# A change to a kernel

A Trainium2 kernel in raw Bass. Each change is traced through the code before it is run; then its result is given, and at the end why.

## The inputs

From the reference program:

~~~python
D_MODEL = 1024
BATCH = 1
SEQ = 256
DEPTH = 2
ATTN_HEADS = 16
HEAD_DIM = 64
ATTN_WIDTH = ATTN_HEADS * HEAD_DIM
IDX_HEADS = 8
IDX_DIM = 64
IDX_SCALE = (IDX_HEADS ** -0.5) * (IDX_DIM ** -0.5)
TOPK_MAX = 256
Q_BLOCK = 128
ROPE_THETA = 10000.0
D_INNER = 2 * D_MODEL
SSM_HEAD_DIM = 64
SSM_HEADS = D_INNER // SSM_HEAD_DIM
SSM_GROUPS = 4
HEADS_PER_GROUP = SSM_HEADS // SSM_GROUPS
D_STATE = 128
SSM_CONV = 4
SSM_CHUNK = 256
XBC_WIDTH = D_INNER + 2 * SSM_GROUPS * D_STATE
D_FF = 2816
FFN_CONV = 3
EPS = 1e-6
SPLITS = (ATTN_WIDTH, ATTN_WIDTH, ATTN_WIDTH, IDX_HEADS * IDX_DIM, IDX_DIM, IDX_HEADS,
          D_INNER, XBC_WIDTH, SSM_HEADS, D_MODEL, D_MODEL)
IN_WIDTH = sum(SPLITS)
SPLIT_POINTS = tuple(int(v) for v in np.cumsum(SPLITS)[:-1])
MLA_HEADS = 8
MLA_NOPE = 64
MLA_ROPE = 32
MLA_QK = MLA_NOPE + MLA_ROPE
MLA_V = 64
MLA_Q_RANK = 384
MLA_KV_RANK = 256
ROPE_BASE = 10000.0
GLA_HEADS = 4
GLA_DK = 64
GLA_DV = 128
GLA_GATE_RANK = 16
GLA_TAU = 16.0
def setup_inputs(seed=0):
    out = dict(first_inputs(seed))
    for name, value in second_inputs(seed + 1).items():
        if name != "x":
            out[name + "_2"] = value
    return out
def setup_inputs(seed=0):
    import zlib
    import numpy as np
    out = dict(_drawn_inputs(seed))
    spreads = {}
    factors = {'q_norm_g': 6.884,
     'k_norm_g': 6.712,
     'ssm_conv_b': 8.0,
     'd_skip': 3.078,
     'ffn_conv_b': 8.0,
     'norm1_g_2': 3.066,
     'mla_q_norm_g_2': 8.0,
     'mla_kv_norm_g_2': 8.0,
     'mla_q_head_g_2': 8.0,
     'mla_k_head_g_2': 8.0,
     'gla_b_gate_2': 3.114,
     'gla_out_g_2': 6.472,
     's5_lam_re_2': 64.0,
     's5_lam_im_2': 24.192,
     's5_b_re_2': 33.864,
     's5_b_im_2': 34.128,
     's5_c_re_2': 34.016,
     's5_c_im_2': 34.672,
     's5_log_dt_2': 25.488,
     's5_b_glu_2': 62.724,
     'gate_b_2': 8.0,
     'norm2_g_2': 4.225}
    for name, (base, spread) in spreads.items():
        noise = np.random.default_rng([zlib.crc32(name.encode()), seed]).standard_normal(out[name].shape)
        drawn = base * np.exp(spread * noise) if base else spread * noise
        out[name] = __import__('jax').numpy.asarray(drawn.astype(out[name].dtype))
    for name, factor in factors.items():
        out[name] = (out[name] * factor).astype(out[name].dtype)
    return out
~~~

## The kernel

This version passes the check below. Parts that the changes do not touch are left out, as marked.

~~~python
# ... lines 1 to 4 stand in the diff
from concourse import mybir
F32 = mybir.dt.float32
F32R = mybir.dt.float32r
I32 = mybir.dt.int32
ACT = mybir.ActivationFunctionType
ALU = mybir.AluOpType
T = 256
NEG = -1e30
# ... lines 13 to 26 left out
    at, n = {}, 0
# ... lines 28 to 36 left out
    at, n = {}, 0
    for name, k in CONSTS:
        at[name] = (n, k)
# ... lines 40 to 42 left out
    at, n = const_columns()
# ... lines 44 to 77 left out
class Unit:
    def __init__(self, block, parts, src, mode):
        self.block, self.parts, self.src, self.mode = block, parts, src, mode
        self.nk = block[3]
        self.n = sum(m for _, m in block[4])
        self.first = self.last = False
class Group:
# ... lines 85 to 90 stand in the diff
        at, parts = 0, []
        for h, segs in enumerate(halves):
            m = sum(x for _, x in segs)
            parts.append((h, at, m))
            at += m
        return Group(kind, l, gi, [Unit((name, l, 0, KC, tuple(s for g in halves for s in g)), parts, src, "split")])
    units = []
    for k0 in range(0, KC, 8):
        for h, segs in enumerate(halves):
            units.append(Unit((name, l, k0, min(8, KC - k0), tuple(segs)), [(h, 0, sum(m for _, m in segs))], src,
                              "split"))
    return Group(kind, l, gi, units)
def groups_of(kind, l, name, KC, c0, n, src):
    return [split_group(kind, l, gi, name, KC, halves, src) for gi, halves in enumerate(pair_banks(chunks(c0, n)))]
def tokens_group(kind, l, gi, name, parts, width):
    units = []
    for k0, nk, segs in parts:
        m = sum(x for _, x in segs)
        units.append(Unit((name, l, k0, nk, tuple(segs)), [(0, 0, m)], "h", ("tokens", width)))
    return Group(kind, l, gi, units)
def stage_a(l):
# ... lines 112 to 118 left out
    v = [tokens_group("v", l, j, w, [(k0, 4, [(2048 + 256 * j, 256)]) for k0 in (0, 4)], T) for j in range(4)]
# ... lines 120 to 124 left out
    out = groups_of("res", l, "w_out", 8, 0, 8, "m")
# ... lines 126 to 130 left out
def native_group(kind, l, gi, name, KC, halves, src, mode="native"):
    at, parts = 0, []
# ... lines 133 to 136 left out
    return Group(kind, l, gi, [Unit((name, l, 0, KC, tuple(s for g in halves for s in g)), parts, src, mode)])
def stage_c(l):
# ... lines 139 to 145 left out
    gv = [tokens_group("gv", l, j, w, [(k0, 4, [(1184 + 256 * j, 256)]) for k0 in (0, 4)], T) for j in range(2)]
# ... lines 147 to 156 left out
    out = groups_of("res", l, "w_out_2", 8, 0, 8, "m2")
    return (su + cq + ckv + pe + gq + gk + gv + gr[:1] + uq[:2] + gr[1:] + uq[2:] + uk[:2] + g[1][:1] + uk[2:]
            + uv[:1] + g[1][1:2] + uv[1:] + g[1][2:] + b[1] + g[0] + glu + g[2] + b[0] + b[2] + out)
def stage_d(l):
    return groups_of("ff", l, "w_ff1_2", 8, 0, 32, "h") + groups_of("res", l, "w_ff2_2", 32, 0, 8, "f2")
STAGES = [(stage_a, 0), (stage_b, 0), (stage_a, 1), (stage_b, 1), (stage_c, 0), (stage_d, 0), (stage_c, 1),
          (stage_d, 1)]
class Plan:
    def __init__(self):
        self.units, self.groups, self.base, self.stage_of = [], [], [], []
        offset, nsplit, prev = 0, 0, {}
        by_half = {}
        for st, (build, l) in enumerate(STAGES):
            self.base.append(len(self.units))
            first = len(self.groups)
            for g in build(l):
                g.stage = st
                banks = (6, 7, 0, 1, 2, 3) if build in (stage_b, stage_d) else (2, 3) if g.kind == "res" else (0, 1)
                g.bank = banks[(len(self.groups) - first) % len(banks)]
                if g.kind == "cq" and g.gi == 0:
# ... lines 177 to 182 stand in the diff
                    offset += 128 * x.nk * x.n
                    x.split = not (isinstance(x.mode, str) and x.mode.startswith("native"))
                    x.half = None
                    if x.split:
                        x.half = nsplit % NHALF
                        x.half_before = by_half.get(x.half)
                        by_half[x.half] = x.i
                        nsplit += 1
                    self.units.append(x)
                g.units[0].first = g.units[-1].last = True
                g.end = g.units[-1].i
                self.groups.append(g)
        self.base.append(len(self.units))
        self.opens = set(self.base[:8]) | {g.units[0].i for g in self.groups
                                           if g.kind == "res" and g.gi == 0 and g.stage in (0, 2, 4, 6)}
        self.words = offset
        self.ended = {g.end: g for g in self.groups}
# ... lines 200 to 205 stand in the diff
            x.pool = x.split and STAGES[x.stage][0] is stage_c and u in (15, 18, 20, 23)
class Sig:
    def __init__(self, sem):
        self.sem, self.at, self.n, self.counted = sem, {}, 0, False
    def inc(self, *key, by=1):
        self.n += by
        if key:
            assert self.counted == (key in self.at) and (not self.counted or self.at[key] == self.n), key
            self.at[key] = self.n
        return self.sem
# ... lines 216 to 220 left out
    def then_inc(self, *a):
        return self
# ... lines 223 to 230 left out
    def wait_ge(self, *events):
        for sem, value in events:
            if self.seen.get(sem.name, 0) < value:
                self.eng.wait_ge(sem, value)
                self.seen[sem.name] = value
# ... lines 236 to 266 left out
def program(nc, io):
    plan = Plan()
    units = plan.units
    ctx = ExitStack()
    with ctx:
        def sb(name, shape, dt=F32):
            return ctx.enter_context(nc.sbuf_tensor(name, shape, dt))
        def sem(name):
            return ctx.enter_context(nc.semaphore(name))
        sigs = []
        def sig(name):
            sigs.append(Sig(sem(name)))
# ... lines 279 to 281 left out
        XT = sb("XT", [128, 8, T])
# ... lines 283 to 297 left out
        base = int(nc.sbuf_base)
# ... lines 299 to 305 left out
        bank = [ctx.enter_context(nc.psum_tensor(f"bank{i}", [128, 512], F32)) for i in range(8)]
# ... lines 307 to 330 left out
        GA, GM, MS = ar(oGA, 8, T), ar(oGM, 8, T), ar(oMS, 512)
# ... lines 332 to 348 left out
        SU, U = ar(a2["SU"], 4, T), ar(a2["U"], 16, 64)
# ... lines 350 to 377 left out
        unit_done = sig("unit_done")
        hi_done, lo_vector, lo_gpsimd = sig("hi_done"), sig("lo_vector"), sig("lo_gpsimd")
        ev_scalar, ev_vector = sig("bank_scalar"), sig("bank_vector")
        sums_done, norm_scalar, norm_vector = sig("sums_done"), sig("norm_scalar"), sig("norm_vector")
        start_scalar, start_vector = sig("start_scalar"), sig("start_vector")
        out_done = sig("out_done")
        opened = sig("opened")
        FREED_BY_VECTOR = {"su", "xc", "ao", "so", "res", "up", "pe", "b0", "b1", "b2"}
        def bank_free(g):
            engines = [ev_vector, ev_scalar] if g.kind == "pe" else [ev_vector if g.kind in FREED_BY_VECTOR else ev_scalar]
            return [s(*g.key, g.stage) for s in engines]
        def lo_done(x):
            return (lo_gpsimd if x.pool else lo_vector)(x.i)
        def raw_free(x):
            return lo_done(x) if x.split else unit_done(x.i)
        def raw(x):
            return ring[:, x.i % NSLOT, 0:x.nk * x.n]
        def half(tile, x):
            return tile[:, x.half, 0:x.nk * x.n]
# ... lines 397 to 400 left out
        def h_ready(st, c):
            return norm_vector("lo", st, c)
        agenda = {}
        for st, (build, l) in enumerate(STAGES):
            for table, of in ((A_TICKS, stage_a), (C_TICKS, stage_c)):
                if build is of:
                    for name, slots in table.items():
                        for s in slots:
                            agenda.setdefault(plan.base[st] + s, []).append((name, l))
        for l in range(2):
            st = 3 + 2 * l
            for s in S5_TICKS[STAGES[st][0]]:
                agenda.setdefault(plan.base[st] + s, []).append(("s5set", l))
        ada_at = {}
        for n, j in enumerate(range(16, 48)):
            ada_at[plan.base[0] + 30 + 2 * n] = (0, j)
        for j in range(24):
            ada_at[plan.base[1] + 1 + 5 * j // 2] = (1, j)
# ... lines 419 to 432 stand in the diff
            e.dma_start(XT[:, :, :], io["xt"].rearrange("p (a b) -> p a b", b=T)).then_inc(in_xt.inc("in", by=16), 16)
            for j in range(0, 16, 2):
                e.dma_start(ar(1024 * j, 1024), io["wada"][0, j]).then_inc(ada_first[j].inc("in", by=16), 16)
            for x in units:
                if x.i >= NSLOT:
                    p.wait_ge(raw_free(units[x.i - NSLOT]))
# ... lines 439 to 449 stand in the diff
                for i, (a, b) in enumerate(pairs):
                    ins = e.matmul(out, a, b, start=(start and i == 0), stop=(stop and i == len(pairs) - 1))
                return ins
            def sums(c, tile, st, start):
                ins = mm(bank[4][:, 0:T], [(con("ones"), tile)], start=start, stop=(c == 7))
                ins.then_inc(sums_done.inc("sum", st, c), 1)
            def busy(n):
                for i in range(n):
                    mm(bank[5][:, 0:T], [(con("ones"), con("tri0"))])
            def boundary(st):
                if st in LATE:
# ... lines 461 to 469 stand in the diff
                    sums(c, square_tile(c), st, start=(c == 0))
                if st:
                    busy(5)
            def attn(l, L, par):
                kw, c0 = 128 * (par + 1), 128 * par
                p.wait_ge(ev_scalar("iq", l, par, 2 * l))
# ... lines 476 to 501 left out
            def rope_pe(L, l, bi, xq, xk, ones, perm, n):
                yield
                p.wait_ge(L.A("sq", l, bi))
# ... lines 505 to 668 left out
            def norms(l):
                L = LB
                for X, n, key in ((CQ, 3, "cq"), (CKV, 2, "ckv")):
                    yield
                    p.wait_ge(L.A(key + "sq", l))
# ... lines 674 to 678 left out
            def heads(l, par):
# ... lines 680 to 682 left out
                for bi in (par, par + 2):
                    yield
                    p.wait_ge(L.A("sq", m, bi), L.V("pe2", m, bi))
# ... lines 686 to 771 left out
            SOURCE = {"h": (HTH, HTL), "m": (HTH, HTL), "m2": (HTH, HTL), "o": (OTH, OTL), "y": (XCH, XCL),
# ... lines 773 to 801 left out
            def unit(x):
                g = x.group
                b = bank[g.bank]
                if x.split:
                    wh, wl = chunk3(half(WH, x), x), chunk3(half(WL, x), x)
                    p.wait_ge(lo_done(x))
                else:
                    wn = chunk3(raw(x), x)
                    p.wait_ge(weights_in[x.i % NSLOT](x.i))
                if x.first and g.before:
                    p.wait_ge(*bank_free(g.before))
                if x.mode == "split":
                    hi, lo = SOURCE[x.src]
# ... lines 815 to 825 stand in the diff
                    for h, at, m in x.parts:
                        ins = mm(b[0:m, h * T:h * T + T], [(wn[:, k, at:at + m], src[:, k, :]) for k in range(x.nk)])
                elif x.mode == "native tokens":
                    p.wait_ge(chunk_ready(x, 0))
                    for t in range(2):
                        ins = mm(b[:, t * T:t * T + x.n],
                                 [(CKV[:, k, 128 * t:128 * t + 128], wn[:, k, :]) for k in range(x.nk)])
                else:
                    width, k0 = x.mode[1], x.block[2]
                    for t in range(2):
                        tk = slice(128 * t, 128 * t + 128)
                        for k in range(x.nk):
                            p.wait_ge(chunk_ready(x, k0 + k))
                            c = k0 + k
# ... lines 840 to 843 left out
                ins.then_inc(unit_done.inc(x.i), 1)
            def opening(xs):
                hi, lo = SOURCE[xs[0].src]
                for k in range(8):
                    p.wait_ge(chunk_ready(xs[0], k))
                    for x in xs:
                        if k == 0:
                            p.wait_ge(lo_done(x))
                            if x.first and x.group.before:
                                p.wait_ge(*bank_free(x.group.before))
                        h, at, m = x.parts[0]
                        wh, wl = chunk3(half(WH, x), x), chunk3(half(WL, x), x)
                        o = bank[x.group.bank][0:m, h * T:h * T + T]
                        alone = x is xs[2]
                        mm(o, [(wh[:, k, :], hi[:, k, :]), (wh[:, k, :], lo[:, k, :])], start=(k == 0 and x.first),
# ... lines 859 to 861 left out
                        if k == 7:
                            ins.then_inc(unit_done.inc(x.i), 1)
                    if xs[0].stage in RAW and xs[0].src == "h":
# ... lines 865 to 867 left out
                        if k == 3:
                            p.wait_ge(norm_vector("sq", st, 2))
                            sums(5, square_sum, st, start=True)
                            for c in (6, 7):
                                p.wait_ge(norm_scalar("sq", st, c))
# ... lines 873 to 879 left out
            for u in range(len(units) + 1):
                g = plan.ended.get(u - 3)
                if g and g.kind == "res" and g.gi == 2 and g.stage < 7 and g.stage + 1 not in LATE + RAW:
                    p.wait_ge(norm_vector("sq", g.stage + 1, 2))
# ... lines 884 to 886 left out
                if u in plan.base:
                    boundary(plan.base.index(u))
                if u - 4 in plan.base and plan.base.index(u - 4) in LATE:
                    st = plan.base.index(u - 4)
                    p.wait_ge(norm_vector("sq", st, 2))
                    sums(5, square_sum, st, start=True)
                    for c in (6, 7):
                        p.wait_ge(norm_scalar("sq", st, c))
                        sums(c, square_tile(c), st, start=False)
# ... lines 896 to 899 left out
                if u in plan.opens:
                    opening(units[u:u + 3])
                elif u - 1 not in plan.opens and u - 2 not in plan.opens:
                    unit(units[u])
            assert all(next(s, "end") == "end" for s in live.values())
        S5_TILES = [(scr[:, 4, :], scr[:, 5, :], scr[:, 6, :], trig_flat),
                    (scr[:, 4, :], trig_flat, scr[:, 8, :], scr[:, 7, :])]
        def square_tile(c):
            return scr[:, 5 + c // 2 % 2, T * (c % 2):T * (c % 2) + T]
        square_sum = scr[:, 8, 0:T]
        def urgent(g):
            return (g.kind in ("so", "b2") and g.gi == 3) or g.kind == "glu"
        def residual_ready(st, c):
            l = STAGES[st - 1][1]
            return ev_vector("res", l, c // 2, st - 1) if c % 2 else ev_vector("half", l, c // 2, st - 1)
        def norm_tile(c):
            return scr[:, c // 2, T * (c % 2):T * (c % 2) + T]
        LATE = (5, 7)
        RAW = (4, 6)
        rstd = scr[:, 7, 0:T]
# ... lines 920 to 934 stand in the diff
                    e.add_instruction(mybir.InstLoadActFuncSet(name=f"I-{4000000 + table[1]}", act_func_set_id=need,
                                                               ins=[], outs=[]))
                if func is None:
                    return None
                kw = {}
                if bias is not None:
                    kw["bias"] = bias
                if scale is not None:
                    kw["scale"] = scale
                if accum is not None:
                    kw["accum_out"] = accum
                return e.activation(out, a, func, **kw)
            def hi(x):
                p.wait_ge(weights_in[x.i % NSLOT](x.i))
                if x.half_before is not None:
                    p.wait_ge(unit_done(x.half_before))
                act(half(WH, x), raw(x), ACT.Copy).then_inc(hi_done.inc(x.i), 1)
            def rsqrt(out, src, n, S, *key, rows_=128):
                act(out, src, ACT.Ln, scale=1.0 / n, bias=con("eps", rows_=rows_)).then_inc(S.inc(), 1)
                p.wait_ge(S.now())
                act(out, out, ACT.Exp, scale=-0.5).then_inc(S.inc(*key), 1)
            def raw_high(st, c):
# ... lines 957 to 962 stand in the diff
                    p.wait_ge(unit_done(plan.closing[st - 1].end))
                    for c in range(8):
                        p.wait_ge(residual_ready(st, c))
                        act(HTH[:, c, :], XT[:, c, :], ACT.Identity, scale=col("norm2_g_2", l, c)).then_inc(
                            norm_scalar.inc("hi", st, c), 1)
                    p.wait_ge(norm_vector("sq", st, 1))
                    for c in (6, 7):
                        act(square_tile(c), XT[:, c, :], ACT.Square).then_inc(norm_scalar.inc("sq", st, c), 1)
                    return
                act(None, None, None)
# ... lines 973 to 985 stand in the diff
                p.wait_ge(sums_done("sum", st, 7), in_cst("in"))
                rsqrt(rstd, bank[4][:, 0:T], 1024, norm_scalar, "rs", st)
                if ab:
                    p.wait_ge(ada_vec("part", l, 2 * (st % 2)))
                for c in range(8):
                    p.wait_ge(norm_vector("t", st, c))
                    if st in RAW:
                        p.wait_ge(opened("chunk", st, c) if c < 7 else unit_done(plan.base[st] + 2))
# ... lines 994 to 997 left out
                    ins.then_inc(norm_scalar.inc("hi", st, c), 1)
            def evac(g, s):
                k, l, gi = g.key
                ps, st = bank[g.bank], g.stage
# ... lines 1002 to 1004 left out
                if s == 0:
                    p.wait_ge(unit_done(g.end))
                if s == 0 and k in plain:
                    dst, how = plain[k]
                    if how == "pair":
                        ins = act(dst[:, 2 * gi:2 * gi + 2, :], v2(ps[:, :]), ACT.Copy)
                    else:
                        ins = act(dst[:, :, 256 * gi:256 * gi + 256], v2(ps[:, :]), ACT.Copy)
                    ins.then_inc(ev_scalar.inc(k, l, gi, st), 1)
                elif s == 0 and k == "ik":
                    act(scr[0:40, 4, 0:T], ps[64:104, 0:T], ACT.Copy).then_inc(ev_scalar.inc("dt", l, gi, st), 1)
                    act(IK[0:64, :], ps[0:64, 0:T], ACT.Copy)
                    act(IK[64:128, :], ps[0:64, 0:T], ACT.Copy).then_inc(ev_scalar.inc(k, l, gi, st), 1)
# ... lines 1018 to 1022 left out
                elif s == 2 and k == "xc":
                    p.wait_ge(ev_vector("xc", l, gi, st))
                    x = XC[:, 2 * gi:2 * gi + 2, :]
                    act(x, x, ACT.Silu).then_inc(ev_scalar.inc("silu", l, gi), 1)
                elif s == 0 and k in ("ga", "gm"):
                    dst = (GA if k == "ga" else GM)[:, 2 * gi:2 * gi + 2, :]
                    act(dst, v2(ps[:, :]), ACT.Tanh, scale=0.5).then_inc(ev_scalar.inc(k, l, gi, st), 1)
                elif s == 0 and k == "z":
                    if gi >= 2:
                        p.wait_ge(ev_vector("z", l, gi - 2))
                    act(scr[:, 7 + gi % 2, :], ps[:, :], ACT.Silu).then_inc(ev_scalar.inc(k, l, gi, st), 1)
# ... lines 1034 to 1037 left out
                elif s == 1 and k == "res" and gi < 3 and st < 7:
                    p.wait_ge(residual_ready(st + 1, 2 * gi + 1))
                    if gi == 2:
                        p.wait_ge(norm_vector("sq", st + 1, 0))
                    act(scr[:, 5 + gi % 2, :], flat(XT[:, 2 * gi:2 * gi + 2, :]), ACT.Square).then_inc(
# ... lines 1043 to 1046 left out
                elif k == "up":
# ... lines 1048 to 1055 left out
                    elif s == 1:
                        p.wait_ge(ev_vector("up", l, gi, st))
                        act(t[:, T:512], t[:, T:512], ACT.Silu).then_inc(ev_scalar.inc("gated", l, gi), 1)
# ... lines 1059 to 1067 left out
                elif s == 0 and k == "gr":
                    act(GR[:, 2 * gi:2 * gi + 2, :], v2(ps[:, :]), ACT.Silu).then_inc(ev_scalar.inc(k, l, gi, st), 1)
# ... lines 1070 to 1076 left out
                elif s == 0 and k == "pe":
                    act(glr, ps[0:16, 0:T], ACT.Copy).then_inc(ev_scalar.inc("glr", l, gi, st), 1)
                    act(PE2, ps[64:96, 0:T], ACT.Square).then_inc(ev_scalar.inc(k, l, gi, st), 1)
                elif s == 0 and k in ("g0", "g1", "g2"):
                    br = int(k[1])
                    p.wait_ge(norm_vector("hg", l))
# ... lines 1083 to 1107 left out
                elif s == 0 and k == "ff":
                    if gi >= 5:
                        p.wait_ge(ev_vector("ff2lo", l, gi - 5))
                    act(scr[:, gi % 5, :], ps[:, :], ACT.Relu).then_inc(ev_scalar.inc(k, l, gi, st), 1)
# ... lines 1112 to 1115 left out
            def rope_act(L, m, bi, xq, xk, n, width, ready):
                p.wait_ge(*ready)
                act(L.s[0][0:n, :], xq, ACT.Square).then_inc(L.A.inc(), 1)
                act(L.s[1][0:n, :], xk, ACT.Square).then_inc(L.A.inc("sq", m, bi), 1)
# ... lines 1120 to 1171 left out
            def ssd(l):
# ... lines 1173 to 1175 left out
                act(ea, rows[:, 64 + 32 * l:96 + 32 * l], ACT.Exp).then_inc(L.A.inc(), 1)
                p.wait_ge(L.A.now())
                act(tmp, tmp, ACT.Exp, scale=-1.0).then_inc(L.A.inc("exp", l), 1)
                yield
                p.wait_ge(L.V("one", l))
                act(adt, tmq, ACT.Ln).then_inc(L.A.inc("log", l), 1)
# ... lines 1182 to 1230 left out
            def gla(l):
# ... lines 1232 to 1239 left out
                act(L.s[1], L.s[1], ACT.Exp, scale=-1.0).then_inc(L.A.inc(), 1)
                p.wait_ge(L.A.now())
                act(L.s[1], L.s[1], ACT.Ln, bias=1.0).then_inc(L.A.inc("log", l), 1)
# ... lines 1243 to 1245 left out
                act(KT, BC, ACT.Exp, scale=-1.0).then_inc(L.A.inc("eb", l), 1)
                yield
                p.wait_ge(L.V("bd", l))
                act(L.s[1], L.s[1], ACT.Exp).then_inc(L.A.inc("kend", l), 1)
# ... lines 1250 to 1253 left out
                for h in range(5):
                    if h < 4:
# ... lines 1256 to 1261 left out
                        act(s, OG[:, h, :], ACT.Square).then_inc(L.A.inc("osq", l, h), 1)
# ... lines 1263 to 1271 left out
            def norms(l):
                L = LB
                for X, n, key in ((CQ, 3, "cq"), (CKV, 2, "ckv")):
# ... lines 1275 to 1280 left out
                    ins.then_inc(L.A.inc(key + "sq", l), 1)
# ... lines 1282 to 1285 left out
            def heads(l, par):
                L, m, st = (LB, LA)[par], 4 + l, 4 + 2 * l
                for bi in (par, par + 2):
                    p.wait_ge(ev_scalar("q2", l, bi, st), ev_scalar("k2", l, bi, st))
                    p.wait_ge((L.V("oglo", l, 1) if par else L.V("ckv", l)) if bi == par else L.V("k", m, par))
                    act(L.s[0][0:96, :], ar(a2["QH"] + 512 * bi, 512, p1=96), ACT.Square).then_inc(L.A.inc(), 1)
                    act(L.s[1][0:64, :], ar(a2["KH"] + 512 * bi, 512, p1=64), ACT.Square).then_inc(
# ... lines 1293 to 1295 left out
                    for i in (1, 0):
                        act(L.s[i], L.b[i][:, :], ACT.Ln, scale=1.0 / 96, bias=con("eps")).then_inc(L.A.inc(), 1)
                    p.wait_ge(L.A.now())
                    for i in (1, 0):
                        act(L.s[i], L.s[i], ACT.Exp, scale=-0.5).then_inc(L.A.inc("rs", m, bi, i), 1)
# ... lines 1301 to 1309 left out
            def s5set(l):
# ... lines 1311 to 1313 left out
                act(step, col("s5_log_dt_2", l, 0, 16), ACT.Exp).then_inc(L.A.inc("step", l), 1)
# ... lines 1315 to 1322 left out
                p.wait_ge(L.V("half", l))
                act(cs, tm, ACT.Sin).then_inc(L.A.inc("cos", l), 1)
                for i in range(29):
                    yield
            def s5(l):
# ... lines 1328 to 1345 left out
                def out(h, r, b):
                    p.wait_ge(L.P("y5", l, h))
                    for j in range(4):
                        dst = SU[32 * r:32 * r + 32, :, :].rearrange("p c (k j) -> p c k j", j=4)[:, :, :, j]
                        ins = act(dst, v2(b[32 * j:32 * j + 32, 256 * (r % 2):256 * (r % 2) + 256], 4), ACT.Copy)
                    ins.then_inc(L.A.inc(*(("y5", l, h) if r % 2 else ())), 1)
                def tanh(cp):
                    p.wait_ge(L.V("gelu", l, cp))
                    act(L.s[cp], L.s[cp], ACT.Tanh, scale=float(np.sqrt(2 / np.pi))).then_inc(L.A.inc("tanh", l, cp), 1)
# ... lines 1355 to 1416 left out
            e.dma_start(cols[:, 0:NCOL], io["cols"]).then_inc(in_cols.inc("in", by=16), 16)
            e.dma_start(posi, io["pos"].partition_broadcast(128)).then_inc(in_pos.inc("in", by=16), 16)
            e.dma_start(silc, io["crow"].partition_broadcast(128)).then_inc(in_c.inc("in", by=16), 16)
            for j in range(1, 16, 2):
                e.dma_start(ar(1024 * j, 1024), io["wada"][0, j]).then_inc(ada_first[j].inc("in", by=16), 16)
            e.dma_start(rows[:, :], io["rows"].partition_broadcast(128)).then_inc(in_rows.inc("in", by=16), 16)
            p.wait_ge(in_c("in"))
            act(silc, silc, ACT.Silu).then_inc(start_scalar.inc("c"), 1)
            x, y = scr[:, 4, 0:T], scr[:, 4, T:512]
            p.wait_ge(start_vector("angle"))
            act(trig[:, 1, :], x, ACT.Sin).then_inc(start_scalar.inc(), 1)
            act(y, x, ACT.Abs).then_inc(start_scalar.inc("abs"), 1)
            p.wait_ge(start_vector("half"))
            act(trig[:, 0, :], y, ACT.Sin).then_inc(start_scalar.inc("trig"), 1)
# ... lines 1431 to 1434 left out
            for u in range(len(units) + 1):
                if u == 0:
                    for x in units[0:3]:
                        hi(x)
                if u < len(units) and u in plan.base:
                    boundary(plan.base.index(u))
                g, early = plan.ended.get(u - 1), None
                if g and urgent(g):
                    early = plan.ended.get(u - 2) if g.kind == "b2" else None
                    if early:
                        evac(early, 1)
                    evac(g, 0)
                    evac(g, 1)
                if u + 3 < len(units) and units[u + 3].split and not (u in plan.base and plan.base.index(u) in RAW):
                    hi(units[u + 3])
                for s in range(3):
# ... lines 1451 to 1456 stand in the diff
                    next(live[key])
            assert all(next(s, "end") == "end" for s in live.values())
        def vector_program(e):
            p = Prog(e)
            def serial(ins, S, *key):
                ins.then_inc(S.inc(*key), 1)
                p.wait_ge(S.now())
            def lo(x):
# ... lines 1465 to 1477 stand in the diff
                    elif st in (1, 3):
                        ins = e.scalar_tensor_tensor(x, y, mod[:, l, 40 + c:41 + c], x, ALU.mult, ALU.add)
                    elif st in (4, 6):
                        ins = e.scalar_tensor_tensor(x, y, 0.5, x, ALU.mult, ALU.add)
                    else:
                        p.wait_ge(norm_vector("factor", st))
                        serial(e.tensor_tensor(scaled[h], y, rstd, ALU.mult), ev_vector)
                        ins = e.tensor_tensor(x, scaled[h], x, ALU.add)
                    ins.then_inc(ev_vector.inc("res" if h else "half", l, g.gi, st), 1)
            def raw_low(st, l, c):
                p.wait_ge(norm_scalar("hi", st, c))
                e.scalar_tensor_tensor(HTL[:, c, :], XT[:, c, :], col("norm2_g_2", l, c), HTH[:, c, :].bitcast(F32),
                                       ALU.mult, ALU.subtract).then_inc(norm_vector.inc("lo", st, c), 1)
            def raw_low_of(name, st, c):
                p.wait_ge(norm_scalar("rawhi", st, c))
                e.scalar_tensor_tensor(HTL[:, c, :], XT[:, c, :], col(name, STAGES[st][1], c),
                                       HTH[:, c, :].bitcast(F32), ALU.mult, ALU.subtract).then_inc(
                                           norm_vector.inc("rawlo", st, c), 1)
            def factor(st):
                p.wait_ge(sums_done("sum", st, 7))
                serial(e.tensor_scalar(rstd, bank[4][:, 0:T], 1.0 / 1024, 1e-6, ALU.mult, ALU.add), norm_vector)
                e.reciprocal(rstd, rstd).then_inc(norm_vector.inc("factor", st), 1)
            def boundary(st):
                if st in LATE:
# ... lines 1502 to 1513 stand in the diff
                if st == 0:
                    p.wait_ge(in_xt("in"), in_cols("in"))
                if st < 4:
                    p.wait_ge(ada_vec("part", l, 2 * (st % 2)))
                if st in RAW:
                    raw_low_of("norm1_g_2", st, 6)
                    raw_low_of("norm1_g_2", st, 7)
                    lo(units[plan.base[st] + 3])
                p.wait_ge(norm_scalar("rs", st))
                def low(c):
                    p.wait_ge(norm_scalar("hi", st, c))
# ... lines 1525 to 1530 left out
                    ins.then_inc(norm_vector.inc("lo", st, c), 1)
                for c in range(8):
# ... lines 1533 to 1536 left out
                    e.scalar_tensor_tensor(norm_tile(c), XT[:, c, :], gain, rstd, ALU.mult, ALU.mult).then_inc(
                        norm_vector.inc("t", st, c), 1)
# ... lines 1539 to 1542 left out
                if st in (4, 6):
                    e.tensor_scalar(hg, col("gate_b_2", l, 0, 24), 0.5, None, ALU.mult).then_inc(norm_vector.inc(), 1)
                    e.tensor_scalar(hglu, col("s5_b_glu_2", l, 0, 4), 0.5, None, ALU.mult).then_inc(
                        norm_vector.inc("hg", l), 1)
            def conv(name, ntap, l, cs, outs, ps, ready, g):
# ... lines 1548 to 1560 left out
            def evac(g, s):
                k, l, gi = g.key
                ps, st = bank[g.bank], g.stage
                c2 = slice(2 * gi, 2 * gi + 2)
                if s == 0:
                    p.wait_ge(unit_done(g.end))
                if s == 0 and k == "su":
                    p.wait_ge(norm_scalar("rs", st))
# ... lines 1569 to 1585 left out
                elif s == 0 and k == "ao":
                    p.wait_ge(ev_scalar("ga", l, gi, st))
                    d = GA[:, c2, :]
                    e.scalar_tensor_tensor(d, d, 1.0, v2(ps[:, :]), ALU.add, ALU.mult).then_inc(
# ... lines 1590 to 1601 left out
                elif s == 1 and k == "res" and st < 7:
                    p.wait_ge(norm_scalar("sq", st + 1, 2 * gi + 1))
# ... lines 1604 to 1606 left out
                    else:
                        p.wait_ge(norm_vector("sq", st + 1, gi - 1))
                        serial(e.tensor_tensor(square_sum, square_sum, t[:, 0:T], ALU.add), norm_vector)
                        ins = e.tensor_tensor(square_sum, square_sum, t[:, T:512], ALU.add)
                    ins.then_inc(norm_vector.inc("sq", st + 1, gi), 1)
# ... lines 1612 to 1629 left out
                elif s == 0 and k == "b1":
                    p.wait_ge(ev_scalar("g1", l, gi, st), LA.V("og", l, 3))
                    e.scalar_tensor_tensor(MG[:, c2, :], GX[:, c2, :], 1.0, v2(ps[:, :]), ALU.add, ALU.mult).then_inc(
# ... lines 1633 to 1928 left out
            def heads(l, par):
                L, m = (LB, LA)[par], 4 + l
                for bi in (par, par + 2):
# ... lines 1932 to 1935 left out
                    p.wait_ge(L.A("sq", m, bi))
# ... lines 1937 to 1963 left out
            def s5set(l):
# ... lines 1965 to 1977 left out
                e.tensor_scalar(tm, tm, -1.0, float(np.pi / 2), ALU.mult, ALU.add).then_inc(V.inc("half", l), 1)
# ... lines 1979 to 2060 left out
            def s5(l):
# ... lines 2062 to 2070 left out
                def kernel_():
# ... lines 2072 to 2077 left out
                    own = v2(trig_flat[96:128, :], 16)
# ... lines 2079 to 2081 left out
                def table(i, h):
                    return ar(a2["TAB"] + 1024 * i + 512 * h, 512)
                def back_turn(h):
                    a0, a1, a2_, a3 = S5_TILES[h]
                    p.wait_ge(L.P("in", l, h))
                    e.tensor_tensor(a0, g_re, table(0, h), ALU.mult).then_inc(V.inc(), 1)
                    serial(e.tensor_tensor(a1, g_im, table(1, h), ALU.mult), V)
                    e.tensor_tensor(a0, a0, a1, ALU.add).then_inc(V.inc(), 1)
                    e.tensor_tensor(a2_, g_re, table(1, h), ALU.mult).then_inc(V.inc(), 1)
# ... lines 2091 to 2102 left out
                def turn(h):
                    a0, a1, a2_, a3 = S5_TILES[h]
                    p.wait_ge(V.now())
                    e.tensor_tensor(a1, a2_, table(0, h), ALU.mult).then_inc(V.inc(), 1)
                    serial(e.tensor_tensor(a3, a0, table(1, h), ALU.mult), V)
                    e.tensor_tensor(a1, a1, a3, ALU.subtract).then_inc(V.inc(), 1)
                    e.tensor_tensor(a2_, a2_, table(1, h), ALU.mult).then_inc(V.inc(), 1)
                    serial(e.tensor_tensor(a0, a0, table(0, h), ALU.mult), V)
                    serial(e.tensor_tensor(a2_, a2_, a0, ALU.add), V, "states", l, h)
                def out(r):
                    p.wait_ge(L.P("y5", l, 1))
                    for j in range(4):
                        dst = SU[32 * r:32 * r + 32, :, :].rearrange("p c (k j) -> p c k j", j=4)[:, :, :, j]
# ... lines 2116 to 2187 left out
                e.tensor_copy(KH[64:128, 0, :], LB.b[0][64:128, 0:T]).then_inc(LB.V.inc("key", l), 1)
                yield
            def ada(l, j, tile, ready):
                p.wait_ge(ready, start_scalar("c"))
                e.tensor_tensor_reduce(tile, tile, silc, 1.0, 0.0, ALU.mult, ALU.add, mod[:, l, j:j + 1]).then_inc(
                    ada_vec.inc("sum", l, j), 1)
                part = {15: 0, 23: 1, 47: 2}.get(j)
                if part is not None:
# ... lines 2196 to 2218 left out
            e.tensor_scalar(y, y, -1.0, float(np.pi / 2), ALU.mult, ALU.add).then_inc(start_vector.inc("half"), 1)
            for j in range(16):
                ada(0, j, ar(1024 * j, 1024), ada_first[j]("in"))
            live = {}
            for u in range(len(units) + 1):
                if u == 0:
                    for x in units[0:3]:
# ... lines 2226 to 2231 stand in the diff
                if g and urgent(g):
                    early = plan.ended.get(u - 2) if g.kind == "b2" else None
                    evac(g, 0)
                    if early:
                        evac(early, 1)
                    evac(g, 1)
                for v in (() if u in plan.opens else (u + 2, u + 3) if u + 1 in plan.opens else (u + 2,)):
                    if v - 3 in plan.base and plan.base.index(v - 3) in RAW:
                        continue
                    if v < len(units) and units[v].split and not units[v].pool:
                        lo(units[v])
                for s in range(3):
                    g = plan.ended.get(u - 1 - s)
                    if g and not urgent(g) and not (g.kind == "res" and g.gi == 3) and not (g is early and s == 1):
                        evac(g, s)
                if u - 3 in ada_at:
                    l, j = ada_at[u - 3]
                    ada(l, j, adabuf[ada_order.index((l, j)) % 2], ada_in[ada_order.index((l, j)) % 2](l, j))
# ... lines 2250 to 2253 left out
            assert all(next(s, "end") == "end" for s in live.values())
        def gpsimd_program(e):
# ... lines 2256 to 2269 left out
            for u in range(len(units)):
                if u + 3 < len(units) and units[u + 3].pool:
                    x = units[u + 3]
                    p.wait_ge(hi_done(x.i))
                    e.tensor_tensor(half(WL, x), raw(x), half(WH, x).bitcast(F32), ALU.subtract).then_inc(
                        lo_gpsimd.inc(x.i), 1)
                if u in ada_at:
                    n = ada_order.index(ada_at[u])
                    p.wait_ge(unit_done(u - 1))
                    if n > 1:
                        p.wait_ge(ada_vec("sum", *ada_order[n - 2]))
                    l, j = ada_at[u]
                    e.dma_start(adabuf[n % 2], io["wada"][l, j]).then_inc(ada_in[n % 2].inc(l, j, by=16), 16)
                for l in range(2):
                    at = u - plan.base[3 + 2 * l]
                    if at == 2:
                        p.wait_ge(h_ready(3 + 2 * l, 7))
                        e.dma_start(ar(a2["C0"], 512), io["s5"][l, 0]).then_inc(s5_in.inc(by=16), 16)
                        e.dma_start(ar(a2["U"], 512), io["s5"][l, 1]).then_inc(s5_in.inc(l, by=16), 16)
                        e.dma_start(wgate, io["wgate"][l]).then_inc(wgate_in.inc(l, by=16), 16)
# ... lines 2290 to 2296 left out
                    if at == 0:
                        p.wait_ge(unit_done(plan.base[4 + 2 * l] - 1))
# ... lines 2299 to 2350 left out
    at, n = vec_columns()
# ... lines 2352 to 2360 left out
    for name, l, k0, nk, segs in blocks:
# ... lines 2362 to 2383 left out
    at, n = vec_columns()
# ... lines 2385 to 2400 left out
~~~

## The check

Each version is built for the chip and then run in the instruction-level simulator with its race detector on. The run must end, and the outputs must be finite and agree with the reference within bounds. A version can fail by a data race, a semaphore race, a deadlock, NaN or inf, wrong values, a read of memory that it has not written, or a refusal by the build. The simulator fills memory that was never written with NaN and refuses most reads of bytes that still belong to an earlier tile. The race detector takes semaphore waits and drains, with what follows from them, as order. Queue order serves between TensorE's matmuls and transposes, except in the row-tile case below; on another engine it does not order a compute instruction's write after an earlier compute instruction's read, whatever the distance. It also counts as data races, when nothing orders them, two engines on one PSUM bank and 32-partition quadrant, reads included; two matmuls from different row tiles of one tiling mode into one bank and quadrant; and two Pool instructions in which different Q7 cores both read or both write the same 16 partitions, the cores being counted from each operand's start partition. A wait on an engine's compute instruction covers its earlier compute instructions. Most reads of SBUF or PSUM bytes last written under another tensor's name are refused, padding included.

## Change 1, to the kernel above

~~~diff
--- before.py
+++ after.py
@@ -1,4 +1,3 @@
-import itertools
 from contextlib import ExitStack
 import numpy as np
 import concourse.bass as bass
@@ -85,6 +84,7 @@
     def __init__(self, kind, l, gi, units):
         self.kind, self.l, self.gi, self.units = kind, l, gi, units
         self.key = (kind, l, gi)
+        self.apart = None
 def split_group(kind, l, gi, name, KC, halves, src, cross=False):
     per = sum(m for segs in halves for _, m in segs)
     if KC * per <= SLOT:
@@ -177,6 +177,8 @@
                     g.bank = 5
                 g.before = prev.get(g.bank)
                 prev[g.bank] = g
+                if g.kind == "res" and g.gi == 3:
+                    prev[self.groups[-1].bank] = g
                 for x in g.units:
                     x.group, x.stage, x.i = g, st, len(self.units)
                     x.offset = offset
@@ -200,6 +202,8 @@
         for st in range(8):
             [g for g in self.groups if g.stage == st][-1].closing = True
         self.closing = [[g for g in self.groups if g.stage == st][-1] for st in range(8)]
+        for g in self.closing:
+            g.apart = self.groups[self.groups.index(g) - 1]
         for x in self.units:
             b = self.base[x.stage + 1] - self.base[x.stage]
             u = x.i - self.base[x.stage]
@@ -419,14 +423,8 @@
         for n, j in enumerate(range(24, 48)):
             ada_at[plan.base[2] + 32 + 5 * n // 2] = (1, j)
         ada_order = [ada_at[u] for u in sorted(ada_at)]
-        TABLES = {0: (ACT.Exp, ACT.Tanh), 6: (ACT.Exp, ACT.Ln), 18: (ACT.Silu, ACT.Tanh, ACT.Sin)}
-        looked_up = []
-        def act_set(loaded, at):
-            ahead = looked_up[at:at + 200]
-            if not ahead or loaded in TABLES and ahead[0] in TABLES[loaded]:
-                return loaded
-            return max((t for t in TABLES if ahead[0] in TABLES[t]), key=lambda t: len(
-                list(itertools.takewhile(lambda f: f in TABLES[t], ahead))))
+        def act_set(x):
+            return 6 if x in (ACT.Ln, ACT.Exp, None) else 18 if x in (ACT.Silu, ACT.Tanh, ACT.Sin) else None
         def sync_program(e):
             p = Prog(e)
             e.dma_start(cst[:, :], io["cst"]).then_inc(in_cst.inc("in", by=16), 16)
@@ -439,11 +437,14 @@
                 src = io["w"][x.offset:x.offset + 128 * x.nk * x.n].rearrange("(p f) -> p f", p=128)
                 e.dma_start(raw(x), src).then_inc(weights_in[x.i % NSLOT].inc(x.i, by=16), 16)
             dst = io["out"].rearrange("p (a b) -> p a b", b=T)
-            for gi in range(4):
+            for gi in range(3):
                 p.wait_ge(ev_vector("res", 1, gi, 7))
                 e.dma_start(dst[:, 2 * gi:2 * gi + 2, :], XT[:, 2 * gi:2 * gi + 2, :]).then_inc(
                     out_done.inc("out", gi, by=16), 16)
-            p.wait_ge(out_done("out", 3))
+            for c, key in ((6, "half"), (7, "res")):
+                p.wait_ge(ev_vector(key, 1, 3, 7))
+                e.dma_start(dst[:, c, :], XT[:, c, :]).then_inc(out_done.inc("out", c, by=16), 16)
+            p.wait_ge(out_done("out", 7))
         def tensor_program(e):
             p = Prog(e)
             def mm(out, pairs, start=True, stop=True):
@@ -461,9 +462,9 @@
                     busy(2)
                 if st in LATE or st in RAW:
                     return
-                if st:
-                    busy(2)
                 for c in (range(8) if st == 0 else (6, 7)):
+                    if c == 7 and st:
+                        busy(2)
                     p.wait_ge(norm_scalar("sq", st, c))
                     if c == 0:
                         p.wait_ge(in_cst("in"))
@@ -815,11 +816,15 @@
                     k0, KC = x.block[2], g.units[-1].block[2] + g.units[-1].nk
                     for h, at, m in x.parts:
                         o = b[0:m, h * T:h * T + T]
+                        if g.apart and h:
+                            o = bank[g.apart.bank][0:m, T:512]
+                            p.wait_ge(*bank_free(g.apart))
+                        own = KC <= 8 or g.apart
                         for k in range(x.nk):
                             p.wait_ge(chunk_ready(x, k0 + k))
                             a, z = wh[:, k, at:at + m], wl[:, k, at:at + m]
-                            mm(o, [(a, hi[:, k0 + k, :]), (a, lo[:, k0 + k, :])], start=(k0 + k == 0 and (h == 0 or KC <= 8)), stop=False)
-                            ins = mm(o, [(z, hi[:, k0 + k, :])], start=False, stop=(k0 + k == KC - 1 and (x.last or KC <= 8)))
+                            mm(o, [(a, hi[:, k0 + k, :]), (a, lo[:, k0 + k, :])], start=bool(k0 + k == 0 and (h == 0 or own)), stop=False)
+                            ins = mm(o, [(z, hi[:, k0 + k, :])], start=False, stop=bool(k0 + k == KC - 1 and (x.last or own)))
                 elif x.mode == "native":
                     src = CQ if x.src == "cq" else CKV
                     p.wait_ge(chunk_ready(x, 0))
@@ -920,15 +925,9 @@
         scaled = [scr[:, 7 + h, T:512] for h in range(2)]
         def scalar_program(e):
             p = Prog(e)
-            table = [None, 0, 0]
-            counting = not looked_up
+            table = [None, 0]
             def act(out, a, func, bias=None, scale=None, accum=None):
-                need, special = table[0], func in sum(TABLES.values(), ())
-                if special and counting:
-                    looked_up.append(func)
-                elif special or func is None:
-                    need = act_set(table[0], table[2])
-                table[2] += special
+                need = act_set(func)
                 if need is not None and need != table[0]:
                     table[0] = need
                     table[1] += 1
@@ -957,6 +956,14 @@
                 p.wait_ge(residual_ready(st, c))
                 act(HTH[:, c, :], XT[:, c, :], ACT.Identity, scale=col("norm1_g_2", STAGES[st][1], c)).then_inc(
                     norm_scalar.inc("rawhi", st, c), 1)
+            def before_boundary(st):
+                if st in LATE:
+                    return
+                p.wait_ge(residual_ready(st, 6))
+                if st in RAW:
+                    raw_high(st, 6)
+                p.wait_ge(norm_vector("sq", st, 1))
+                act(square_tile(6), XT[:, 6, :], ACT.Square).then_inc(norm_scalar.inc("sq", st, 6), 1)
             def boundary(st):
                 l, ab = STAGES[st][1], st < 4
                 if st in LATE:
@@ -973,13 +980,12 @@
                 if st == 0:
                     p.wait_ge(in_xt("in"))
                 if st in RAW:
-                    raw_high(st, 6)
                     raw_high(st, 7)
-                for c in (range(8) if st == 0 else (6, 7)):
+                for c in (range(8) if st == 0 else (7,)):
                     if st:
                         p.wait_ge(residual_ready(st, c))
-                    if c >= 4:
-                        p.wait_ge(sums_done("sum", st, c - 4) if st == 0 else norm_vector("sq", st, 1))
+                    elif c >= 4:
+                        p.wait_ge(sums_done("sum", st, c - 4))
                     act(square_tile(c), XT[:, c, :], ACT.Square).then_inc(norm_scalar.inc("sq", st, c), 1)
                 if st in RAW:
                     hi(units[plan.base[st] + 3])
@@ -1451,6 +1457,8 @@
                     g = plan.ended.get(u - 1 - s)
                     if g and not urgent(g) and not (g.kind == "res" and s == 0) and not (g is early and s == 1):
                         evac(g, s)
+                if u + 1 in plan.base[1:8]:
+                    before_boundary(plan.base.index(u + 1))
                 for key in agenda.get(u, ()):
                     if key not in live:
                         live[key] = make[key[0]](key[1])
@@ -1465,13 +1473,15 @@
                 p.wait_ge(hi_done(x.i))
                 e.tensor_tensor(half(WL, x), raw(x), half(WH, x).bitcast(F32), ALU.subtract).then_inc(
                     lo_vector.inc(x.i), 1)
-            def residual(g, l):
+            def residual(g, l, halves=(0, 1)):
                 st, ps = g.stage, bank[g.bank]
-                p.wait_ge(unit_done(g.end))
                 if st < 4:
                     p.wait_ge(ada_vec("part", l, 1 + st % 2))
-                for h in range(2):
+                for h in halves:
+                    p.wait_ge(unit_done(g.units[h - 2].i))
                     c = 2 * g.gi + h
+                    if g.apart and h:
+                        ps = bank[g.apart.bank]
                     x, y = XT[:, c, :], ps[:, h * T:h * T + T]
                     if st in (0, 2):
                         ins = e.scalar_tensor_tensor(x, y, hgain[:, c:c + 1], x, ALU.mult, ALU.add)
@@ -1502,12 +1512,12 @@
                     l = STAGES[st][1]
                     raw_low(st, l, 0)
                     raw_low(st, l, 1)
-                    residual(plan.closing[st - 1], l)
+                    residual(plan.closing[st - 1], l, (1,))
                     for c in range(2, 8):
                         raw_low(st, l, c)
                     return
                 if st:
-                    residual(plan.closing[st - 1], STAGES[st - 1][1])
+                    residual(plan.closing[st - 1], STAGES[st - 1][1], (1,))
                 if st == 8:
                     return
                 l = STAGES[st][1]
@@ -2226,6 +2236,9 @@
                         lo(x)
                 if u in plan.base:
                     boundary(plan.base.index(u))
+                if u + 1 in plan.base[1:]:
+                    st = plan.base.index(u + 1)
+                    residual(plan.closing[st - 1], STAGES[st - 1][1], (0,))
                 if u - 6 in plan.base and plan.base.index(u - 6) in LATE:
                     factor(plan.base.index(u - 6))
                 g, early = plan.ended.get(u - 1), None
~~~

### Trace

1. The hunks in order.
 - `itertools` import is dropped.
 - `Group` gains `apart = None`.
 - `Plan` sets `prev[self.groups[-1].bank] = g` for each res group 3, and sets `apart` on the eight closing groups.
 - `act_set` becomes a fixed map: 6, 18 or None.
 - The last output DMA is split into chunks 6 and 7 (`out_done` keys 6, 7).
 - `busy(2)` (bank 5) moves between sums 6 and 7.
 - `unit` sends the h=1 half of a closing group to `bank[g.apart.bank][0:m, T:512]`, with new start/stop flags.
 - `act` loses its lookahead.
 - Scalar gets `before_boundary` (HTH chunk 6, `square_tile(6)`, `norm_scalar`), and outside st=0 and the LATE stages `boundary` keeps only chunk 7 of these.
 - `residual` takes `halves` and waits `g.units[h - 2].i`. Half 0 of the closing group runs at u = base-1, half 1 in `boundary`.

2. Is `g.units[h - 2]` always the half h unit? `split_group` yields one unit if `KC * per <= SLOT`. SLOT is not printed, but `opening` takes three units and uses only `x.parts[0]` of each, from res group 0 too, so a res group at KC=8 has two units, h=0 and h=1. At KC=32 the loop gives k0=0 h0, k0=0 h1, ..., k0=24 h0, k0=24 h1. So `units[-2]` is the last h=0 unit and `units[-1]` the last h=1 unit in both cases.

3. Which bank is `apart`? Stage d has 16 ff groups and 4 res: indices 18 and 19 mod 6 are 0 and 1, so res 2 is in bank 6 and res 3 in bank 7. In stages a and c res alternates over (2, 3). When `prev[self.groups[-1].bank] = g` runs, g is not yet appended, so `groups[-1]` is res 2. `groups_of` produces the four consecutively, and stages c and d print `out`/res last; stage a's return is left out, yet its closing group is handled by the same key ("res", 3). The two banks differ in every case.

4. Does h=1 overwrite res 2 before it is read? `p.wait_ge(*bank_free(g.apart))` waits on `ev_vector("res", l, 2, st)`, incremented with h=1 of res 2's residual, after the "half" increment on the same engine. The later stages of that evacuation (`s == 1`) read XT and scr, not the bank. The matmul is ordered after every read.

5. Flags. For KC=32, h=0 starts at k0+k=0 in bank 7; h=1 starts at its own k0+k=0 in bank 6. The PSUM page says a first matmul clears bits for the whole bank on its quadrants; res 2 is complete and read by then, and the two running sums are in different banks, so neither clears the other. Middle units (k0=8, 16) have start False and accumulate. For groups without `apart`, `own` is None when KC>8, and `bool(...)` gives the former flags: h=1 without start, into cleared bits.

6. Can Vector read a bank while PE writes it? For a closing group, half 0 is read from g.bank after `unit_done(units[-2])`, while PE writes h=1 to apart's bank. That is separate. For a nonclosing KC=32 group, `residual` would wait only for `units[-2]` while `units[-1]` writes the same bank. But those calls come from `evac`, which opens with `p.wait_ge(unit_done(g.end))` at s=0. That line keeps the wait complete.

7. Who next writes the borrowed bank? The next planned group there has `before = g` and waits `ev_vector("res", l, 3, st)`, the last half's increment. Groups following on g.bank also have g as before. The helper matmuls on banks are partly left out; after an ordinary boundary, the opening waits all eight chunks, chunk 7 of which follows residual half 1, so later PE work has that order too.

8. Deadlock, KC=8, with n the next base: res 2 is units n-4 and n-3, res 3 is n-2 and n-1. PE unit n-1 waits on Vector's residual of res 2, in Vector's u=n-2. Before it Vector does lo(n), needing Scalar's hi(n) at u=n-3, which waits on the earlier user of the half buffer; even a spacing of 2 would give n-2, before n-1. Vector at u=n-1 waits on unit n-2, which does not depend on that iteration's lo(n+1), lo(n+2). Scalar at u=n-1 does hi(n+2), evac(res 2, 1), then `before_boundary`, waiting "half" from Vector's start of u=n-1. Vector's evac(res 2, 1) then waits Scalar's square of chunk 5, issued before `before_boundary`. No cycle closes. For KC=32 the first h=1 unit is n-7 and res 2's evacuation is at u=n-8, again earlier.

9. `before_boundary` buffers. `square_tile(6)` is `scr[:, 6, 0:256]`, the first half of res 1's square tile; `norm_vector("sq", st, 1)` is waited first, and Vector read res 1's tile before it. Chunk 7's write to `scr[:, 6, 256:512]` no longer waits itself, but Scalar already made that wait in `before_boundary` for every st in 1, 2, 3, 4, 6. For st=0 the `elif` keeps the sums wait.

10. RAW stages 4 and 6: `raw_high(st, 6)` now writes HTH chunk 6 while unit n-1 may run. Does that unit read HTH? Stage 5's res source is "f2"; "h" belongs to the ff units, all before n-2. Scalar waits "half", which followed `unit_done(n-2)`, covering them. Stage 3's builder and the "f" tiles are left out; the stages whose printed sources are "m" or "m2" precede non-RAW stages, and LATE returns at once and still waits `unit_done(plan.closing[st - 1].end)`.

11. LATE on Vector: raw_low 0, raw_low 1, residual half 1, raw_low 2 to 7. Scalar's chunk 6 needs "half" (done at n-1), chunk 7 needs "res", done after raw_low 1. Order holds. At st=8, u=len(units)-1 does half 0, u=len(units) half 1; `plan.base[1:]` includes the final entry.

12. Half 0 for st 5 and 7 needs `norm_vector("factor", st)`, made at base+6 by the same engine; for st<4 the `ada_vec` part was already needed by res 0.

13. Activation tables: Exp was in sets 0 and 6, Tanh in 0 and 18, Ln in 6, Silu/Sin in 18 by the old TABLES; the new map picks a containing set each time, and other functions load none, as before. No printed line still names `looked_up`, `TABLES` or `itertools`. Load names still count up uniquely.

14. Output DMAs: chunk 6 goes after "half", chunk 7 after "res", disjoint bytes. The five transfers raise `out_done` to 80, and the only wait, key 7, is the full total, so partial completions cannot satisfy it. The shared accumulation in bank 4 is undisturbed by `busy(2)` in bank 5.

15. Weighing: no fault was found. The riskiest access is the h=1 matmul into the bank of res 2, closed by `p.wait_ge(*bank_free(g.apart))` and, for later users, by the `prev` line. The remaining doubt lies in left-out helper bank use and sources. The forecast is a pass.

Verdict before the run: it passes the check (chance of passing: 87 in 100).

### Result

The version passed the check. It also gave the right result on a Trainium2 chip.

## Why change 1 passed

A near version failed with a data race:

~~~text
PsumBankConflict: PSUM bank conflict (core 0): DVE READ(bank2) and the earlier PE WRITE(bank2) both use PSUM bank 2, partitions 0-31, and nothing orders them: the earlier instruction is PE instruction #3109 and engine DVE is only synchronized with PE instructions through #3090.
Prior Instruction I-4791 :  PE Matmult out=[dt.float32@bank2_set+256:[[512, 128], [1, 256]]] in=[dt.float32r@HTH_set+1536:[[2048, 128], [1, 256]], dt.float32r@WH_set+768:[[4096, 128], [1, 128]]] start_tensor_calc=False stop_tensor_calc=False tile_size=(128, 128) tile_position=(0, 0) 
[cut]
~~~

From that version to this one:

~~~diff
--- before.py
+++ after.py
@@ -85,4 +85,5 @@
         self.kind, self.l, self.gi, self.units = kind, l, gi, units
         self.key = (kind, l, gi)
+        self.apart = None
 def split_group(kind, l, gi, name, KC, halves, src, cross=False):
     per = sum(m for segs in halves for _, m in segs)
@@ -177,4 +178,6 @@
                 g.before = prev.get(g.bank)
                 prev[g.bank] = g
+                if g.kind == "res" and g.gi == 3:
+                    prev[self.groups[-1].bank] = g
                 for x in g.units:
                     x.group, x.stage, x.i = g, st, len(self.units)
@@ -200,4 +203,6 @@
             [g for g in self.groups if g.stage == st][-1].closing = True
         self.closing = [[g for g in self.groups if g.stage == st][-1] for st in range(8)]
+        for g in self.closing:
+            g.apart = self.groups[self.groups.index(g) - 1]
         for x in self.units:
             b = self.base[x.stage + 1] - self.base[x.stage]
@@ -812,9 +817,13 @@
                     for h, at, m in x.parts:
                         o = b[0:m, h * T:h * T + T]
+                        if g.apart and h:
+                            o = bank[g.apart.bank][0:m, T:512]
+                            p.wait_ge(*bank_free(g.apart))
+                        own = KC <= 8 or g.apart
                         for k in range(x.nk):
                             p.wait_ge(chunk_ready(x, k0 + k))
                             a, z = wh[:, k, at:at + m], wl[:, k, at:at + m]
-                            mm(o, [(a, hi[:, k0 + k, :]), (a, lo[:, k0 + k, :])], start=(k0 + k == 0 and (h == 0 or KC <= 8)), stop=False)
-                            ins = mm(o, [(z, hi[:, k0 + k, :])], start=False, stop=(k0 + k == KC - 1 and (x.last or KC <= 8)))
+                            mm(o, [(a, hi[:, k0 + k, :]), (a, lo[:, k0 + k, :])], start=bool(k0 + k == 0 and (h == 0 or own)), stop=False)
+                            ins = mm(o, [(z, hi[:, k0 + k, :])], start=False, stop=bool(k0 + k == KC - 1 and (x.last or own)))
                 elif x.mode == "native":
                     src = CQ if x.src == "cq" else CKV
@@ -1472,4 +1481,6 @@
                     p.wait_ge(unit_done(g.units[h - 2].i))
                     c = 2 * g.gi + h
+                    if g.apart and h:
+                        ps = bank[g.apart.bank]
                     x, y = XT[:, c, :], ps[:, h * T:h * T + T]
                     if st in (0, 2):
~~~

The easiest place to break is Vector's early read of the closing group's first half. `residual(plan.closing[st - 1], STAGES[st - 1][1], (0,))` bypasses `evac`, so its only PE wait is `unit_done(g.units[h - 2].i)`, the h=0 unit, while PE goes on to the h=1 unit.

In the near version both halves share one bank. The message names a PE write at `bank2_set+256`, the h=1 columns, against a DVE read of bank 2. Its operands, `HTH_set+1536` and `WH_set+768`, are chunk 6 of a 128-wide unit. DVE is synchronized through #3090 and the write is #3109, 19 later. With three matmuls a chunk that is the first of chunk 6, so #3090 is likely the end of the h=0 unit. The rule, in the message and the PSUM page, is bank × quadrant: disjoint columns do not help.

Here `o = bank[g.apart.bank][0:m, T:512]` moves h=1 to the bank of res 2, and `ps = bank[g.apart.bank]` makes Vector follow. `p.wait_ge(*bank_free(g.apart))` holds PE until res 2 is read, and `prev[self.groups[-1].bank] = g` makes the borrowed bank's next group wait for the closing one. In the original kernel `p.wait_ge(unit_done(g.end))` at the top of `residual` protected the shared bank.

The trace in hindsight. The forecast was right. Step 6 decided it: it separated the closing group's half 0 read from the h=1 writes by bank, and saw that groups outside the closing case keep the `g.end` wait in `evac`. Steps 4 and 7 closed reuse of the borrowed bank. Step 2 inferred two units per KC=8 group without SLOT; the message's chunk stride of 128 (768 / 6) supports it. Steps 3, 7 and 10 leaned on left-out stage and helper lines; the simulator pass and the correct chip result leave no failure there.

To carry over. When a wait is narrowed so that another engine reads one half of a PSUM result early, check that the half still being written lies in another bank or quadrant, and that a borrowed bank has waits both for its previous reader and for its next writer.
